# A change to a kernel

A Trainium2 kernel in raw Bass. Each change is traced through the code before it is run; then its result is given, and at the end why.

## The inputs

From the reference program:

~~~python
D_MODEL = 1024
BATCH = 1
SEQ = 512
DEPTH = 2
DEC_BATCH = 8
DEC_SEQ = 1
PAST_LEN = 1024
PAGE_SIZE = 128
N_MIXERS = 2
N_SWA_LAYERS = (DEPTH + 1) // 2
N_SSM_LAYERS = DEPTH // 2
HEAD_DIM = 64
N_HEADS = D_MODEL // HEAD_DIM
N_KV_HEADS = 4
GQA_GROUP = N_HEADS // N_KV_HEADS
WINDOW = 128
ATTN_BLOCK = WINDOW
CACHE_WIN = min(WINDOW, PAST_LEN)
PROMPT_WIN = min(WINDOW, SEQ)
SSM_GROUP = 16
N_SSM_GROUPS = D_MODEL // SSM_GROUP
SSM_STATE = 64
D_FF = 2816
CONV_W = 3
RMS_EPS = 1e-6
DT_MIN = 1e-3
DT_MAX = 1e-1
kernel_name = "swa_sink_s5_convffn_hybrid_step"
F32 = jnp.float32
~~~

The reference program's inputs, by name, type and shape:

~~~text
x_prompt: float32 [1, 512, 1024]
x_sample: float32 [8, 1, 1024]
cache_k: float32 [1, 8, 128, 4, 64]
cache_v: float32 [1, 8, 128, 4, 64]
state_ssm_re: float32 [1, 8, 64, 64]
state_ssm_im: float32 [1, 8, 64, 64]
state_conv: float32 [2, 8, 2, 5632]
norm_mix: float32 [2, 1024]
norm_ffn: float32 [2, 1024]
w_qkv: float32 [1, 1024, 1536]
w_o: float32 [1, 1024, 1024]
q_norm: float32 [1, 64]
k_norm: float32 [1, 64]
sinks: float32 [1, 16]
ssm_a_re: float32 [1, 64, 64]
ssm_a_im: float32 [1, 64, 64]
ssm_log_dt: float32 [1, 64]
ssm_b_re: float32 [1, 64, 64, 16]
ssm_b_im: float32 [1, 64, 64, 16]
ssm_c_re: float32 [1, 64, 16, 64]
ssm_c_im: float32 [1, 64, 16, 64]
ssm_d: float32 [1, 1024]
w_glu: float32 [1, 1024, 2048]
w_up: float32 [2, 1024, 5632]
conv_w: float32 [2, 3, 5632]
conv_b: float32 [2, 5632]
w_down: float32 [2, 2816, 1024]
~~~

## The kernel

This version passes the check below. Parts that the changes do not touch are left out, as marked.

~~~python
import math
from contextlib import ExitStack
import concourse.bass as bass
from concourse import mybir
ALU = mybir.AluOpType
ACT = mybir.ActivationFunctionType
AX = mybir.AxisListType
F32 = mybir.dt.float32
F32R = mybir.dt.float32r
BF16 = mybir.dt.bfloat16
P = 128
D, SEQ, NS = 1024, 512, 8
TOK = SEQ + NS
HALF = TOK // 2
KT = D // P
FF, F2 = 2816, 5632
NPAIR = FF // P // 2
# ... lines 18 to 21 left out
CH = 8
NC = SEQ // CH
GP = GROUPS // 2
JQ = 4
NJ = GP // JQ
# ... lines 27 to 32 stand in the diff
for _l in range(2):
    if _l:
        STAGES.append(("glu", "wglu", 0, 16, KT))
    for _h in range(2):
        STAGES.append((f"up{_l}{_h}", "wup", (_l * 2 + _h) * 2 * NPAIR, 2 * NPAIR, KT))
        STAGES.append((f"dn{_l}{_h}", "wdn", (_l * 2 + _h) * KT, KT, NPAIR))
BASE, _u = {}, 0
for _s in STAGES:
    BASE[_s[0]] = _u
    _u += _s[3]
ORDER = [s[0] for s in STAGES]
INFO = {s[0]: s for s in STAGES}
NORM_OF = {"qkv": 0, "up00": 1, "up10": 3}
PREPARES = {"wo": 1, "dn01": 2, "glu": 3}
# ... lines 47 to 52 left out
def trunk_program(nc, i, o):
    with ExitStack() as ctx:
        sems = {}
        def sem(name):
            if name not in sems:
                sems[name] = ctx.enter_context(nc.semaphore(name))
            return sems[name]
        cur = [(nc.sbuf_base + 63) // 64 * 64]
        def place(name, cols, dt=F32, at=None):
            size = (cols * (2 if dt == BF16 else 4) + 31) // 32 * 32
            off = cur[0] if at is None else at
            if at is None:
                cur[0] += size
            t = nc.alloc_sbuf_tensor_at(name, [P, cols], dt, offset=off)
            return t, off
        x, _ = place("x", KT * TOK)
        w_raw, w_hi, w_lo = [], [], []
        for b in range(2):
            w_raw.append(place(f"w_raw{b}", NPAIR * P)[0])
            w_hi.append(place(f"w_hi{b}", NPAIR * P, F32R)[0])
# ... lines 73 to 80 stand in the diff
        XW = NC + NS + 1
        UW = NC + 2 * NS
        YW = NC + NS
        cur[0] += 4 * (GROUPS * UW + 2 * GP * XW)
        qkvT, _ = place("qkvT", 12 * TOK, at=D1)
        vtok, _ = place("vtok", NB * 256, at=D1 + 48 * TOK)
        vc, _ = place("vc", NS * 256, at=D1 + 48 * TOK + 4096)
        kc, _ = place("kc", NS * 256, at=D0 + 8 * KT * TOK)
        new_rows, _ = place("new_rows", 512, at=D0 + 8 * KT * TOK + 8192)
        probs = [place(f"probs{b}", NB * 256, at=HX + 4096 * b)[0] for b in range(2)]
        probsT = [place(f"probsT{b}", 7 * P, at=HX + 8192 + 3584 * b)[0] for b in range(2)]
        ksT, _ = place("ksT", NS * 2 * P, at=HX + 15360)
        s_st, _ = place("s_st", P, at=HX + 23552)
        s_pr, _ = place("s_pr", P, at=HX + 24064)
        s_pT, _ = place("s_pT", P, at=HX + 24576)
        qk_rms, _ = place("qk_rms", TOK, at=HX + 25088)
        up_row = [place(f"up_row{b}", UCOL, at=D1 + 2112 * b)[0] for b in range(2)]
# ... lines 98 to 103 stand in the diff
        wst, _ = place("wst", GP * 2 * P, at=HX)
        yc = [place(f"yc{b}", CH * P, at=HX + 4 * CH * P * b)[0] for b in range(2)]
        u_in, _ = place("u_in", GROUPS * UW, at=D1)
        xst, _ = place("xst", GP * 2 * XW, at=D1 + 4 * GROUPS * UW)
        hg, _ = place("hg", KT * TOK, at=D1 + 4 * GROUPS * UW)
        z_hi, _ = place("z_hi", KT * TOK, F32R, at=D1)
        z_lo, _ = place("z_lo", KT * TOK, F32R, at=D1 + 4 * GROUPS * UW)
        glu_in = [place(f"glu_in{b}", TOK, at=D0 + 2112 * b)[0] for b in range(2)]
        glu_out, _ = place("glu_out", TOK, at=D0 + 4224)
        ones, _ = place("ones", P)
        head_mean, _ = place("head_mean", 2 * 2 * QK - 2)
        ident, _ = place("ident", P)
        ident16, _ = place("ident16", P, BF16)
        masks, _ = place("masks", 1024, BF16)
        gains, _ = place("gains", 4 * KT)
        qk_gain, _ = place("qk_gain", 2)
        dskip, _ = place("dskip", GROUPS)
        step_sel, _ = place("step_sel", CH)
        rstd_u, _ = place("rstd_u", UW)
        sink, _ = place("sink", HEADS)
        nsink, _ = place("nsink", HEADS)
        sink_row, _ = place("sink_row", 1)
        nsink_row, _ = place("nsink_row", 1)
        eps, _ = place("eps", 1)
        soft, _ = place("soft", 2 * 16)
        s_soft, _ = place("s_soft", 8)
        sq = [place(f"sq{b}", TOK)[0] for b in range(2)]
        sqs, _ = place("sqs", TOK)
        rstd, _ = place("rstd", TOK)
        cw, _ = place("cw", 44 * 3)
        cb, _ = place("cb", 44)
        cbuf, _ = place("cbuf", 2 * 44 * NS)
        pre, _ = place("pre", 44 * NS)
        crow, _ = place("crow", 44 * 10)
        h0, _ = place("h0", 2 * GP * NS)
        ah0, _ = place("ah0", 2 * GP * NS)
        x_fin, _ = place("x_fin", 2 * GP)
        mag8, _ = place("mag8", GP)
        rec, REC = place("rec", JQ * 2 * P)
        ptmp, _ = place("ptmp", 2 * JQ * 64)
        bb, BB = place("bb", 2 * GP * GC)
        cc, CC = place("cc", 2 * GP * GC)
        NL = 9
        pw, _ = place("pw", NL * 2 * 2 * GP)
        ccd, _ = place("ccd", 4 * JQ * 2 * 2 * GC, at=BB)
        rsb = [sq[1], sqs]
        skip_d, _ = place("skip_d", GROUPS * GC, at=REC)
        vrot = [place(f"vrot{b}", JQ * NC, at=REC + 1024 * b)[0] for b in range(2)]
        vtmp = [place(f"vtmp{b}", JQ * NC, at=REC + 2048 + 1024 * b)[0] for b in range(2)]
        zst = [place(f"zst{b}", 2 * JQ * NC, at=CC + 2048 * b)[0] for b in range(2)]
        head_rows, _ = place("head_rows", QK * P, at=D0 + 16384)
        prm, _ = place("prm", 16 * GP, at=D0 + 8192)
        braw, _ = place("braw", 2 * GP * GC, at=D0)
        btmp, _ = place("btmp", 2 * GP * GC, at=D0 + 4096)
        assert cur[0] <= nc.sbuf_usable_end, (cur[0], nc.sbuf_usable_end)
        ps = ctx.enter_context(nc.psum_tensor("ps", [P, 8, 512], F32))
        def scratch(name, shape):
            return nc.dram_tensor(name, shape, F32).ap()
        g_scr = scratch("g_scr", (NJ, P, JQ * 2 * P))
        c_scr = scratch("c_scr", (NJ, P, JQ * 2 * P))
        e_scr = scratch("e_scr", (NJ, P, 2 * JQ * NC))
        h_scr = scratch("h_scr", (D, TOK))
        def tiles(t, k, n=1, w=TOK):
            return t[:, bass.ds(k * w, n * w)]
        def halves(ap):
            return ap.rearrange("p (h n) -> p h n", h=2)
# ... lines 170 to 175 stand in the diff
        sq_done, sqs_done = sem("sq_done"), sem("sqs_done")
        hx_hi_done, hx_ready = sem("hx_hi_done"), sem("hx_ready")
        stat_done, sd_done, rstd_done = sem("stat_done"), sem("sd_done"), sem("rstd_done")
        op_ready, hid_ready = sem("op_ready"), sem("hid_ready")
# ... lines 180 to 182 left out
        silu_done, hid_prod, hid_hi_done = sem("silu_done"), sem("hid_prod"), sem("hid_hi_done")
        crow_done, crow_out = sem("crow_done"), sem("crow_out")
        out_done = sem("out_done")
        n_out = [0]
        def loop(eng, n, first, body):
            for k in range(first):
                body(k)
            with eng.Fori(first, n) as k:
# ... lines 191 to 194 left out
        def by_step(ap):
            return ap.rearrange("p (c s) -> p s c", s=CH)
# ... lines 197 to 199 left out
        def _(sp):
            def load_unit(stage, n):
                name, w, row, _, kt = INFO[stage]
                for b in range(2):
                    u = BASE[stage] + 2 * n + b
                    sp.wait_ge(lo_done, u + 1)
                    src = i[w][bass.ds(row + 2 * n + b, 1)].rearrange("o p c -> (o p) c")
                    sp.dma_start(w_raw[b][:, 0:kt * P], src).then_inc(w_in[b], 16)
            def load_stage(stage, first=0):
                with sp.Fori(first, INFO[stage][3] // 2) as n:
                    load_unit(stage, n)
# ... lines 211 to 256 left out
            store(o["k_prompt"], tiles(qkvT, 8, 2).rearrange("p (k t) -> p k t", k=2)[:, :, SEQ - P:SEQ])
            store(o["v_prompt"], tiles(qkvT, 10, 2).rearrange("p (k t) -> p k t", k=2)[:, :, SEQ - P:SEQ])
# ... lines 259 to 263 left out
            def conv_out(layer):
                sp.wait_ge(crow_done, 44 * (layer + 1))
                store(o["conv_rows"][layer], crow[:])
                store(o["conv_second"][layer], cbuf[:, 44 * NS:2 * 44 * NS])
            sp.wait_ge(sem("scr_out"), 16 * 3 * NJ)
# ... lines 269 to 280 left out
            sp.wait_ge(units_done, BASE["dn01"] + 2)
            for j in range(NJ):
                sp.dma_start(wst[:, j * 1024:(j + 1) * 1024], g_scr[j]).then_inc(sem("g_in"), 16)
            sp.wait_ge(sem("u_zeroed"), 1)
            for k in range(KT):
                if k % 2 == 0:
                    load_unit(*(("dn01", 2 + k // 2) if k < 4 else ("glu", k // 2 - 2)))
                sp.wait_ge(sem("h_done"), k + 1)
                sp.dma_start(h_scr[k * P:(k + 1) * P, :], tiles(hg, k)).then_inc(sem(f"h_out{k % 2}"), 16)
                if k >= 1:
                    u_tile(k - 1)
            def load_step(j):
# ... lines 293 to 297 left out
                sp.dma_start(recs[j % 2][:], c_scr[j]).then_inc(sem(f"c_in{j % 2}"), 16)
            u_tile(KT - 1)
            sp.wait_ge(units_done, BASE["glu"] + 2)
            load_step(0)
            load_step(1)
            for h in range(2):
                sp.wait_ge(sem("rsb_full"), h + 1)
                sp.wait_ge(sem("toep_zeroed"), h + 1)
                for t in range(CH):
                    n, c = GC * (t + 1), CH * h + t
                    sp.dma_start(toep[0:n, c * 512:(c + 1) * 512],
                                 rsb[h][P - n:P, 0:512]).then_inc(sem(f"toep_in{h}"), 16)
            for j in range(2, NJ):
                load_step(j)
            conv_out(0)
            sp.wait_ge(sem("x_fin_done"), NJ)
            sp.wait_ge(sem("v_used"), NJ)
# ... lines 315 to 321 left out
            for s in ("up10", "dn10", "up11", "dn11"):
                load_stage(s)
            conv_out(1)
            for m in range(KT):
                sp.wait_ge(evac, BASE["dn11"] + m + 3)
                store(o["yT"][m * P:(m + 1) * P, :], tiles(x, m))
            sp.wait_ge(out_done, n_out[0])
        @block.gpsimd
        def _(pool):
# ... lines 331 to 337 left out
            def pre_rows():
# ... lines 339 to 344 left out
                after(pool.tensor_tensor(p3, p3, c3[:, 0], ALU.add))
# ... lines 346 to 351 left out
            def cmul(j, o_re, o_im, a_re, a_im, b_re, b_im, n, conj=False):
# ... lines 353 to 357 left out
                after(tt(o_re, t0, t1, ALU.add if conj else ALU.subtract), j)
                after(tt(t0, a_im, b_re, ALU.mult), j)
                after(tt(t1, a_re, b_im, ALU.mult), j)
                after(tt(o_im, t0, t1, ALU.subtract if conj else ALU.add), j)
            def power(level, kind, j, n):
                res = []
                for ri in range(2):
                    at = ((level * 2 + ri) * 2 + kind) * GP
                    res.append(pw[:, bass.ds(at + j * JQ, JQ)].rearrange("p (q o) -> p q o", o=1)
                               .to_broadcast([P, JQ, n]))
                return res
            def tables(j):
                done[0] = start
                base_step = 0
                r5 = rec[:].rearrange("p (q r s c) -> p q r s c", q=JQ, r=2, s=CH)
                r4 = rec[:].rearrange("p (q r n) -> p q r n", q=JQ, r=2)
                def seed(src, s):
                    for ri in range(2):
                        v = src[:, bass.ds(ri * GP * GC + j * JQ * GC, JQ * GC)].rearrange(
                            "p (q c) -> p q c", q=JQ)
                        after(pool.tensor_copy(r5[:, :, ri, s, :], v), j)
                def blk(ri, s, n):
                    return r4[:, :, ri, s * GC:(s + n) * GC]
                seed(bb, CH - 1)
                for lev, dst, src, n in ((0, 6, 7, 1), (1, 4, 6, 2), (2, 0, 4, 4)):
                    pr, pi = power(lev, 0, j, n * GC)
                    cmul(j, blk(0, dst, n), blk(1, dst, n), blk(0, src, n), blk(1, src, n), pr, pi, n * GC)
                pool.dma_start(g_scr[bass.ds(j, 1)].rearrange("o p c -> (o p) c"), rec[:]).then_inc(scr, 16)
                pool.wait_ge(scr, 48 * j + 16)
                seed(cc, 0)
                pr, pi = power(0, 0, j, GC)
                cmul(j, blk(0, 1, 1), blk(1, 1, 1), blk(0, 0, 1), blk(1, 0, 1), pr, pi, GC, True)
                for ri in range(2):
                    after(pool.tensor_copy(r5[:, :, ri, 0, :], r5[:, :, ri, 1, :]), j)
                for lev, dst, src, n in ((0, 1, 0, 1), (1, 2, 0, 2), (2, 4, 0, 4)):
                    pr, pi = power(lev, 0, j, n * GC)
                    cmul(j, blk(0, dst, n), blk(1, dst, n), blk(0, src, n), blk(1, src, n), pr, pi,
                         n * GC, True)
                pool.dma_start(c_scr[bass.ds(j, 1)].rearrange("o p c -> (o p) c"), rec[:]).then_inc(scr, 16)
                pool.wait_ge(scr, 48 * j + 32)
                e4 = rec[:, 0:2 * JQ * NC].rearrange("p (r q c) -> p r q c", r=2, q=JQ)
                for ri, v in enumerate(power(3, 1, j, 1)):
                    after(pool.tensor_copy(e4[:, ri, :, 0:1], v), j)
                for lev in range(6):
                    n = 1 << lev
# ... lines 403 to 405 left out
                pool.dma_start(e_scr[bass.ds(j, 1)].rearrange("o p c -> (o p) c"),
                               rec[:, 0:2 * JQ * NC]).then_inc(scr, 16)
                pool.wait_ge(scr, 48 * j + 48)
                assert done[0] - start == per[0], done[0] - start
            scr = sem("scr_out")
            per[0] = 2 * 4 + 6 * (3 + 1 + 3 + 6)
            for j in range(NJ):
                tables(j)
            done[0] = start + NJ * per[0]
# ... lines 415 to 426 left out
            pool.wait_ge(hid_ready, 2 * NPAIR)
# ... lines 428 to 431 left out
            pool.wait_ge(units_done, BASE["glu"] + 2)
            for h in range(2):
                pool.memset(toep[:, h * CH * 512:(h + 1) * CH * 512], 0.0).then_inc(sem("toep_zeroed"), 1)
# ... lines 435 to 445 left out
            for j in range(NJ):
# ... lines 447 to 455 left out
                after(tt(out[:, :, 0, :], t0, t1, ALU.subtract))
                tt(t0, z[:, 1], e[:, 0], ALU.mult)
                after(tt(t1, z[:, 0], e[:, 1], ALU.mult))
                tt(out[:, :, 1, :], t0, t1, ALU.add).then_inc(sem("x_done"), 1)
# ... lines 460 to 465 left out
        def _(act):
            def split(u, b, kt):
                act.wait_ge(w_in[b], 8 * (u - b) + 16)
                act.wait_ge(units_done, u + 1)
                act.activation(w_hi[b][:, 0:kt * P], w_raw[b][:, 0:kt * P], ACT.Copy).then_inc(hi_done, 1)
            def norm_in(n, k, b, slots=2):
                if not (n == 0 and isinstance(k, int) and k < 2):
                    act.wait_ge(sqs_done, n * KT + k + 1 - slots)
                act.activation(sq[b][:], tiles(x, k), ACT.Square).then_inc(sq_done, 1)
                if n in HX_NORM:
                    act.activation(tiles(hx_hi, k), tiles(x, k), ACT.Copy,
                                   scale=gains[:, bass.ds(n * KT + k, 1)]).then_inc(hx_hi_done, 1)
                if n == 2:
                    g = gains[:, bass.ds(n * KT + k, 1)]
                    act.activation(hg[:, bass.ds(k * TOK, SEQ)].rearrange("p (s c) -> p s c", s=CH),
                                   by_step(x[:, bass.ds(k * TOK, SEQ)]), ACT.Copy, scale=g)
                    act.activation(hg[:, bass.ds(k * TOK + SEQ, NS)], x[:, bass.ds(k * TOK + SEQ, NS)],
                                   ACT.Copy, scale=g).then_inc(sem("h_done"), 1)
            def norm_sd(n):
                act.wait_ge(stat_done, n + 1)
                act.activation(halves(sq[0][:]), misc[0], ACT.Sqrt, bias=eps[:]).then_inc(sd_done, 1)
            def stage(name, work, last_k=None):
                n = INFO[name][3] // 2
                kt = INFO[name][4]
                nxt = ORDER.index(name) + 1
                k_next = STAGES[nxt][4] if nxt < len(STAGES) else None
                def body(it, k):
                    for b in range(2):
                        u = BASE[name] + 2 * it + b
                        waits_norm = name in NORM_OF and isinstance(it, int) and it == 0 and b == 0
                        if waits_norm and name == "qkv":
                            norm_sd(0)
                        if k:
                            split(u + 2, b, k)
                        if waits_norm and name != "qkv":
                            norm_sd(NORM_OF[name])
                        work(it, b, u)
                first = n - 1 if name == "qkv" else 1 if name[:2] == "up" else 0
                for it in range(first):
                    body(it, kt)
                if first < n - 1:
                    with act.Fori(first, n - 1) as it:
                        body(it, kt)
                body(n - 1, k_next)
            act.wait_ge(sem("gains_in"), 16)
            act.wait_ge(sem("eps_set"), 1)
            for k in range(KT):
                act.wait_ge(sem(f"x_in{k // 2 * 2}"), 16)
                norm_in(0, k, k % 2)
# ... lines 515 to 527 left out
            stage("qkv", prepare)
            act.wait_ge(consts_in, 16 * 18)
            for t in range(QK):
                act.wait_ge(evac, BASE["qkv"] + t + 3)
                if t >= 2:
                    act.wait_ge(sem("qk_summed"), t - 1)
                act.activation(sq[t % 2][:], tiles(qkvT, t), ACT.Square).then_inc(sem("qk_sq"), 1)
            act.wait_ge(sem("qk_summed"), QK)
            act.activation(halves(qk_rms[0:2 * QK, :]), ps[0:2 * QK, 4:6, 0:HALF], ACT.Sqrt,
                           bias=eps[0:2 * QK, :]).then_inc(sem("qk_sd"), 1)
            act.wait_ge(sem("v_turned"), 1)
            act.activation(vtok[:].rearrange("p (b c) -> p b c", b=2), ps[:, 0:2, :],
                           ACT.Copy).then_inc(sem("vtok_done"), 1)
            act.wait_ge(sem("ks_turned"), 1)
            act.activation(ksT[:].rearrange("p (b t) -> p b t", t=P)[:, :, 0:P - 1],
                           ps[:, 4:8, :].rearrange("p b (m t) -> p (b m) t", t=P)[:, :, 0:P - 1],
                           ACT.Copy).then_inc(sem("ksT_done"), 1)
# ... lines 545 to 558 left out
            act.activation(s_st[:].rearrange("p (m e g) -> p e m g", e=2, g=4),
                           ps[:, 4:6, 0:64].rearrange("p e (m g) -> p e m g", g=4),
                           ACT.Copy).then_inc(sem("s_st_done"), 1)
# ... lines 562 to 568 left out
            act.activation(s_pT[:], ps[:, 7, 0:P], ACT.Copy).then_inc(sem("s_pT_done"), 1)
            act.wait_ge(sem("s_out"), 1)
            act.activation(op_hi[:].rearrange("p (k t) -> p k t", k=KT)[:, :, SEQ:TOK],
                           ps[:, 5, 0:NS * KT].rearrange("p (n k) -> p k n", n=NS),
                           ACT.Copy).then_inc(sem("o_hi"), 1)
            def attn_turn(a):
# ... lines 575 to 577 left out
                act.activation(probsT[a % 2][:, 0:512], ps[:, 4, :], ACT.Copy).then_inc(sem("pT_act"), 1)
            def attn_out(a):
                if a % 2:
                    act.wait_ge(sem("pv_done"), a + 1)
                    act.activation(tiles(op_hi, a // 2)[:, 0:SEQ], ps[:, 6 + (a // 2) % 2, :],
                                   ACT.Copy).then_inc(sem("o_hi"), 1)
# ... lines 584 to 590 left out
            def residual(n):
                def work(it, b, u):
                    act.wait_ge(evac, u + 3)
                    norm_in(n, 2 * it + b, b)
                return work
            def ffn(layer, half):
                tb = 44 * layer
# ... lines 598 to 604 stand in the diff
                    act.activation(crow[:, bass.ds(t * 10, 10)], up_row[b][:, UCOL - 10:UCOL],
                                   ACT.Copy).then_inc(crow_done, 1)
                    if not (hb == 0 and isinstance(it, int) and it == 0):
                        act.wait_ge(hid_prod, hb + it)
                    act.activation(conv[b][:], up_row[b][:, 2:UCOL], ACT.Identity,
                                   scale=cw[:, bass.ds(t * 3 + 2, 1)],
                                   bias=cb[:, bass.ds(t, 1)]).then_inc(conv_first, 1)
                    if b == 0:
                        if not isinstance(it, int) or it > 0:
                            hid_hi_of(it - 1)
                        act.wait_ge(conv_done, 2 * (hb + it) + 1)
                        if not (hb == 0 and isinstance(it, int) and it == 0):
                            act.wait_ge(hid_prod, hb + it)
                        act.activation(silu_g[:], conv[0][:], ACT.Silu).then_inc(silu_done, 1)
                if layer == 0 and half == 0:
                    act.wait_ge(sem("attn_stored"), 1)
                if layer == 1 and half == 0:
                    act.wait_ge(crow_out, 1)
# ... lines 623 to 629 stand in the diff
            norm_sd(2)
            for j in range(NJ):
                act.wait_ge(sem("resp_done"), j + 1)
                act.activation(wst[:, j * 1024:j * 1024 + 512], ps[:, 2 * (j % 2), :],
                               ACT.Copy).then_inc(sem("wst_act"), 1)
                if j % 4 == 3:
                    h = j // 4
                    act.activation(rsb[h][:, 0:512], ps[:, 6 + h, :], ACT.Copy).then_inc(sem("rsb_done"), 1)
            for j in range(NJ + 1):
                if j >= 1:
                    c0 = (j - 1) * TOK
                    act.wait_ge(sem("z_turned"), j)
                    act.activation(z_hi[:, c0:c0 + SEQ].rearrange("p (c b s) -> p b s c", b=2, s=CH // 2),
                                   turned, ACT.Copy)
                    act.activation(z_hi[:, c0 + SEQ:c0 + TOK], ps[:, 6, 0:NS], ACT.Copy).then_inc(sem("z_hi"), 1)
                if j == NJ:
# ... lines 646 to 649 left out
                for e in range(2):
                    ins = act.activation(
                        yc[j % 2][0:YW, :].rearrange("n (t q f c) -> n q t f c", t=CH, q=JQ, f=2)[:, :, :, e, :],
                        ps[0:YW, 4 + e, :].rearrange("n (q t c) -> n q t c", q=JQ, t=CH),
                        ACT.Gelu_apprx_tanh)
                ins.then_inc(sem("yc_done"), 1)
            def glu(it, b, u):
                if b == 1:
                    act.wait_ge(units_done, u + 3)
                    act.wait_ge(evac, u + 2)
                    act.activation(halves(glu_in[1][:]), acc(1), ACT.Tanh, scale=0.5).then_inc(sem("tanh_done"), 1)
                    act.wait_ge(sem("glu_done"), it + 1)
                    norm_in(3, it, 0, slots=1)
            stage("glu", glu)
# ... lines 664 to 666 left out
        def _(dve):
# ... lines 668 to 673 left out
            def split(u, b, kt):
                dve.wait_ge(hi_done, u + 1)
                dve.tensor_tensor(w_lo[b][:, 0:kt * P], w_raw[b][:, 0:kt * P],
                                  w_hi[b][:, 0:kt * P].bitcast(F32), ALU.subtract).then_inc(lo_done, 1)
            def norm_in(n, k, b, first=False):
                dve.wait_ge(sq_done, n * KT + k + 1)
                if first:
                    dve.tensor_copy(sqs[:], sq[b][:]).then_inc(sqs_done, 1)
                else:
                    dve.wait_ge(sqs_done, n * KT + k)
                    dve.tensor_tensor(sqs[:], sqs[:], sq[b][:], ALU.add).then_inc(sqs_done, 1)
                if n in HX_NORM:
                    dve.wait_ge(hx_hi_done, HX_NORM[n] * KT + k + 1)
                    dve.scalar_tensor_tensor(tiles(hx_lo, k), tiles(x, k), gains[:, bass.ds(n * KT + k, 1)],
                                             tiles(hx_hi, k).bitcast(F32), ALU.mult,
                                             ALU.subtract).then_inc(hx_ready, 1)
# ... lines 690 to 693 left out
            def stage(name, take, work=None):
                n = INFO[name][3] // 2
                kt = INFO[name][4]
                nxt = ORDER.index(name) + 1
                k_next = STAGES[nxt][4] if nxt < len(STAGES) else None
                def body(it, k):
                    for b in range(2):
                        u = BASE[name] + 2 * it + b
                        waits_norm = name in NORM_OF and isinstance(it, int) and it == 0 and b == 0
                        if waits_norm:
                            if name != "qkv":
                                split(u + 2, b, k)
                            norm_rstd(NORM_OF[name])
                        if take:
                            take(it, b, u)
                        if k and (not waits_norm or name == "qkv"):
                            split(u + 2, b, k)
                        if work:
                            work(it, b, u)
                first = n - 1 if name == "qkv" else 1 if name[:2] == "up" or name in PREPARES else 0
                for it in range(first):
                    body(it, kt)
                if first < n - 1:
                    with dve.Fori(first, n - 1) as it:
                        body(it, kt)
                body(n - 1, k_next)
            dve.memset(eps[:], EPS).then_inc(sem("eps_set"), 1)
            dve.sem_inc(lo_done, 2)
            dve.sem_inc(evac, 2)
# ... lines 723 to 812 left out
            def qkv(it, b, u):
                dve.wait_ge(units_done, u + 3)
                dve.tensor_tensor(halves(tiles(qkvT, 2 * it + b)), acc(b), halves(rstd[:]),
                                  ALU.mult).then_inc(evac, 1)
# ... lines 817 to 822 left out
            for t in range(QK):
                dve.wait_ge(sem("qk_spread"), t + 1)
                g = 0 if t < 8 else 1
                stt(halves(tiles(qkvT, t)), halves(tiles(qkvT, t)), qk_gain[:, g:g + 1], misc[t % 2], ALU.mult,
# ... lines 827 to 830 left out
            dve.tensor_copy(ksT[:].rearrange("p (n k t) -> p n k t", n=NS, k=2)[:, :, :, P - 1:P],
                            tiles(qkvT, 8, 2).rearrange("p (k t o) -> p t k o", k=2, o=1)[:, SEQ:TOK]
# ... lines 833 to 842 left out
            def attn_norm(a):
# ... lines 844 to 846 left out
                after(tt(s[:, 8:12], s[:, 8:12], s[:, 12:16], ALU.add))
# ... lines 848 to 859 left out
            after(tt(s_soft[:, 4:5], s_soft[:, 2:3], s_soft[:, 3:4], ALU.add))
# ... lines 861 to 865 left out
            tt(op_lo[:].rearrange("p (k t) -> p k t", k=KT)[:, :, SEQ:TOK], sc,
               op_hi[:].bitcast(F32).rearrange("p (k t) -> p k t", k=KT)[:, :, SEQ:TOK],
               ALU.subtract).then_inc(op_ready, 1)
# ... lines 869 to 873 left out
            def attn_out(a):
                if a % 2:
                    j = a // 2
                    dve.wait_ge(sem("o_hi"), j + 2)
                    tt(tiles(op_lo, j)[:, 0:SEQ], ps[:, 6 + j % 2, :], tiles(op_hi, j)[:, 0:SEQ].bitcast(F32),
                       ALU.subtract).then_inc(op_ready, 1)
# ... lines 880 to 888 left out
            def residual(name, n=None):
                def take(it, b, u):
                    m = 2 * it + b
                    dve.wait_ge(units_done, u + 3)
                    tt(halves(tiles(x, m)), acc(b), halves(tiles(x, m)), ALU.add).then_inc(evac, 1)
                def work(it, b, u):
                    if n is not None:
                        dve.wait_ge(evac, u + 3)
                        norm_in(n, 2 * it + b, b, isinstance(it, int) and it == 0 and b == 0)
                stage(name, take, work)
            def ffn(layer, half):
                hb = (2 * layer + half) * NPAIR
                if half == 0:
                    dve.wait_ge(sem("pre_done"), layer + 1)
                    if layer == 0:
                        dve.wait_ge(sem("attn_stored"), 1)
                    for b in range(2):
                        ins = dve.memset(up_row[b][:, 0:2], 0.0)
                    after(ins)
# ... lines 908 to 915 stand in the diff
                    if not (hb == 0 and isinstance(it, int) and it == 0):
                        dve.wait_ge(conv_first, n - 1)
                        dve.wait_ge(conv_done, n - 1)
                    tt(halves(up_row[b][:, 2:UCOL]), acc(b), halves(rstd[:]), ALU.mult).then_inc(evac, 1)
                def work(it, b, u):
                    t = 2 * it + b + 22 * half
                    n = 2 * (hb + it) + b
                    dve.wait_ge(evac, u + 3)
                    dve.wait_ge(conv_first, n + 1)
                    c = conv[b]
                    stt(c[:, 0:SEQ], up_row[b][:, 0:SEQ], cw[:, bass.ds(t * 3, 1)], c[:, 0:SEQ],
                        ALU.mult, ALU.add).then_inc(conv_part, 1)
                    tt(c[:, SEQ:TOK], c[:, SEQ:TOK], pre[:, bass.ds(t * NS, NS)], ALU.add)
                    dve.wait_ge(conv_part, n + 1)
                    stt(c[:, 0:SEQ], up_row[b][:, 1:1 + SEQ], cw[:, bass.ds(t * 3 + 1, 1)], c[:, 0:SEQ],
                        ALU.mult, ALU.add).then_inc(conv_done, 1)
                    if b == 0:
                        if not isinstance(it, int) or it > 0:
                            hid_lo_of(it - 1)
                    else:
                        dve.wait_ge(silu_done, hb + it + 1)
                        dve.wait_ge(conv_done, n + 1)
                        if not (hb == 0 and isinstance(it, int) and it == 0):
                            dve.wait_ge(hid_ready, hb + it)
# ... lines 940 to 946 stand in the diff
            tt(skip_d[:].rearrange("p (g c) -> p g c", c=GC),
               dskip[:].rearrange("p (g o) -> p g o", o=1).to_broadcast([P, GROUPS, GC]),
               ident[:, P - GC:P].rearrange("p (o c) -> p o c", o=1).to_broadcast([P, GROUPS, GC]),
               ALU.mult).then_inc(sem("skip_made"), 1)
            sel = rstd_u[:, NS:NS + NC]
            per_step = rstd[:, 0:SEQ].rearrange("p (c s) -> p s c", s=CH)
            u3 = u_in[:].rearrange("p (g c) -> p g c", g=GROUPS)
            def scale_u(k):
                v = u3[:, CH * k:CH * (k + 1), :]
                tt(v, v, rstd_u[:].rearrange("p (o c) -> p o c", o=1).to_broadcast([P, CH, UW]),
                   ALU.mult).then_inc(sem("u_ready"), 1)
            for j in range(NJ):
# ... lines 959 to 968 left out
                if j == 4:
# ... lines 970 to 972 left out
                    for s in range(1, CH):
                        after(stt(sel, per_step[:, s], step_sel[:, s:s + 1], sel, ALU.mult, ALU.add))
                if j >= 5:
                    dve.wait_ge(sem("u_in"), 16 * (CH + 2) * KT)
                    scale_u(j - 5)
                if j % 4 == 3:
# ... lines 979 to 981 left out
                    tt(rsb[h][:, 0:512], rsb[h][:, 0:512], skip_d[:, h * 512:(h + 1) * 512],
                       ALU.add).then_inc(sem("rsb_full"), 1)
# ... lines 984 to 986 left out
            def z_part(j):
# ... lines 988 to 991 left out
                tt(z_lo[:, c0:c0 + SEQ].rearrange(in_steps, b=2, s=CH // 2), turned,
                   z_hi[:, c0:c0 + SEQ].bitcast(F32).rearrange(in_steps, b=2, s=CH // 2), ALU.subtract)
                tt(z_lo[:, c0 + SEQ:c0 + TOK], ps[:, 6, 0:NS],
                   z_hi[:, c0 + SEQ:c0 + TOK].bitcast(F32), ALU.subtract).then_inc(op_ready, 1)
            a4 = ah0[:].rearrange("p (r q n) -> p r q n", r=2, q=GP)
            for j in range(NJ):
# ... lines 998 to 1006 left out
                after(tt(vr[0], vt[0], vt[1], ALU.add))
                tt(vt[0], v[1][:, :, 0:NC], e[:, 0], ALU.mult)
                after(tt(vt[1], v[0][:, :, 0:NC], e[:, 1], ALU.mult))
                after(tt(vr[1], vt[0], vt[1], ALU.subtract))
                for ri in range(2):
                    ins = tt(a4[:, ri, JQ * j:JQ * (j + 1), :], v[ri][:, :, NC:NC + NS],
                             a4[:, ri, JQ * j:JQ * (j + 1), :], ALU.add)
# ... lines 1014 to 1016 left out
                for ri in range(2):
                    for q in range(JQ):
                        at = (ri * JQ + q) * NC
                        ins = dve.tensor_tensor_scan(
                            zst[b][:, at:at + NC],
                            mag8[:, JQ * j + q:JQ * j + q + 1].to_broadcast([P, NC]),
                            vrot[ri][:, q * NC:(q + 1) * NC], 0.0, ALU.mult, ALU.add)
# ... lines 1024 to 1027 left out
            for j in range(NJ - 3, NJ):
                z_part(j)
            def glu(it, b, u):
                dve.wait_ge(units_done, u + 3)
                if b == 0:
                    dve.tensor_copy(halves(glu_in[0][:]), acc(0)).then_inc(evac, 1)
                    dve.wait_ge(evac, u + 3)
                else:
                    dve.wait_ge(sem("tanh_done"), it + 1)
                    stt(glu_out[:], glu_in[1][:], 1.0, glu_in[0][:], ALU.add, ALU.mult).then_inc(evac, 1)
                    dve.wait_ge(evac, u + 3)
                    stt(tiles(x, it), glu_out[:], 0.5, tiles(x, it), ALU.mult, ALU.add).then_inc(sem("glu_done"), 1)
                    dve.wait_ge(sem("glu_done"), it + 1)
                    norm_in(3, it, 0, isinstance(it, int) and it == 0)
            stage("glu", None, glu)
# ... lines 1043 to 1045 left out
        def _(pe):
            def unit(stage, n, b, hi, lo, kwait=None):
                kt = INFO[stage][4]
                u = BASE[stage] + 2 * n + b
                pe.wait_ge(lo_done, u + 3)
                pe.wait_ge(evac, u + 1)
                for k in range(kt):
                    if kwait:
                        pe.wait_ge(kwait[0], kwait[1] + k + 1)
                    wh, wl = w_hi[b][:, k * P:(k + 1) * P], w_lo[b][:, k * P:(k + 1) * P]
                    for h in range(2):
                        c0 = k * TOK + h * HALF
                        xh, xl = hi[:, c0:c0 + HALF], lo[:, c0:c0 + HALF]
                        out = ps[:, 2 * b + h, 0:HALF]
                        pe.matmul(out, wh, xh, start=(k == 0), stop=False)
# ... lines 1061 to 1066 stand in the diff
                    ins = pe.matmul(misc[0][:, h], ones[:], sqs[:, h * HALF:(h + 1) * HALF],
                                    start=True, stop=True)
                ins.then_inc(stat_done, 1)
            def stage(name, hi, lo, ready):
                if name == "qkv":
                    norm_stat(0)
                unit(name, 0, 0, hi, lo, ready)
                if name in NORM_OF and name != "qkv":
                    norm_stat(NORM_OF[name])
                unit(name, 0, 1, hi, lo)
                with pe.Fori(1, INFO[name][3] // 2) as n:
                    for b in range(2):
                        unit(name, n, b, hi, lo)
            pe.sem_inc(units_done, 2)
            pe.wait_ge(consts_in, 16 * 18)
            stage("qkv", hx_hi, hx_lo, (hx_ready, 0))
            pe.wait_ge(sd_done, 1)
            for t in range(QK):
                pe.wait_ge(sem("qk_sq"), t + 1)
                for h in range(2):
                    ins = pe.matmul(ps[0:2 * QK, 4 + h, 0:HALF],
                                    head_mean[:, 2 * (QK - 1 - t):2 * (QK - 1 - t) + 2 * QK],
                                    sq[t % 2][:, h * HALF:(h + 1) * HALF], start=(t == 0), stop=(t == QK - 1))
                ins.then_inc(sem("qk_summed"), 1)
            def spread(t):
# ... lines 1092 to 1094 left out
                for h in range(2):
                    ins = pe.matmul(misc[t % 2][:, h], head_rows[0:2 * QK, t * P:(t + 1) * P],
                                    qk_rms[0:2 * QK, h * HALF:(h + 1) * HALF], start=True, stop=True)
# ... lines 1098 to 1101 left out
            pe.wait_ge(evac, BASE["wo"] + 2)
# ... lines 1103 to 1121 left out
            def scores(a):
# ... lines 1123 to 1130 left out
                for bank in range(2):
                    pe.matmul(ps[:, 2 * b + bank, :], ident16[:], masks[:, bank * 512:(bank + 1) * 512],
                              start=True, stop=False, skip_group_check=True)
                    for blk in (2 * bank, 2 * bank + 1):
# ... lines 1135 to 1137 left out
                        ins = pe.matmul(ps[:, 2 * b + bank, c1 - w:c1],
                                        qkvT[r, (4 * p + g) * TOK + blk * P:(4 * p + g) * TOK + (blk + 1) * P],
                                        qkvT[r, (8 + p) * TOK + k0 * P:(8 + p) * TOK + k0 * P + w],
                                        start=False, stop=(blk % 2 == 1), skip_group_check=True)
# ... lines 1142 to 1207 left out
                if a + 2 < HEADS:
                    scores(a + 2)
                pv(a)
# ... lines 1211 to 1219 stand in the diff
                g4 = wst[:, j * 1024:(j + 1) * 1024].rearrange("p (q r n) -> p q r n", q=JQ, r=2)
                if j == 0:
                    pe.wait_ge(sem("g_in"), 16 * NJ)
# ... lines 1223 to 1251 left out
            def outputs(j):
                pe.wait_ge(sem(f"c_in{j % 2}"), 16 * (j // 2 + 1))
                pe.wait_ge(sem("x_done"), j + 1)
                if j == 0:
                    pe.wait_ge(sem("toep_in0"), 16 * CH)
                    pe.wait_ge(sem("x_seeded"), 1)
                    pe.wait_ge(sem("rsb_done"), 2)
                if j == NJ // 2:
                    pe.wait_ge(sem("toep_in1"), 16 * CH)
# ... lines 1261 to 1263 left out
                t3 = toep[:].rearrange("p (h t g c) -> p h t g c", h=2, t=CH, c=GC)
# ... lines 1265 to 1277 left out
            def turn_outputs(j):
# ... lines 1279 to 1281 left out
                for t in range(CH):
# ... lines 1283 to 1285 left out
            pe.wait_ge(sem("wst_act"), NJ)
            pe.wait_ge(sem("wst_dve"), NJ)
            for j in range(NJ + 3):
                if j < NJ:
                    states_in(j)
                if j >= 3:
                    turn_outputs(j - 3)
                if 2 <= j < NJ + 2:
# ... lines 1294 to 1302 stand in the diff
    from concourse import mybir as _mybir
    from concourse.bass_utils import run_bass_kernel_spmd as _run
    a = {k: np.asarray(v) for k, v in inputs.items()}
    f = a["x_prompt"].dtype
# ... lines 1307 to 1314 left out
    d["wup"] = a["w_up"].reshape(2, KT, P, 2, 2 * NPAIR, P).transpose(0, 4, 3, 2, 1, 5).reshape(-1, P, KT * P)
    d["wdn"] = a["w_down"].reshape(2, 2, NPAIR, P, KT, P).transpose(0, 1, 4, 3, 2, 5).reshape(-1, P, NPAIR * P)
# ... lines 1317 to 1331 left out
    d["dskip"] = np.tile(a["ssm_d"][0].reshape(GROUPS, GC).T, (CH, 1))
    d["step_sel"] = np.kron(np.eye(CH), np.ones((GC, 1))).astype(f)
# ... lines 1334 to 1351 left out
    arrays, ins, res = {}, {}, {}
# ... lines 1353 to 1355 left out
        ins[name] = nc.dram_tensor(f"in_{name}", v.shape, _mybir.dt.from_np(v.dtype), kind="ExternalInput").ap()
# ... lines 1357 to 1372 left out
~~~

## The check

Each version is built for the chip and then run in the instruction-level simulator with its race detector on. The run must end, and the outputs must be finite and agree with the reference within bounds. A version can fail by a data race, a semaphore race, a deadlock, NaN or inf, wrong values, a read of memory that it has not written, or a refusal by the build. The simulator fills memory that was never written with NaN and refuses most reads of bytes that still belong to an earlier tile.

## Change 1, to the kernel above

~~~diff
--- before.py
+++ after.py
@@ -27,6 +27,10 @@
 EPS = 1e-6
 SCALE = HD ** -0.5
 UCOL = 2 + TOK
+LA = 86
+LC = HALF - LA
+WA, WC = HALF + LA, 2 * LC
+WX = 2 * WA + WC
 MAGIC = 12582912.0
 PI = math.pi
 STAGES = [("qkv", "wqkv", 0, 12, KT), ("wo", "wo", 0, 8, KT)]
@@ -73,8 +77,7 @@
             w_lo.append(place(f"w_lo{b}", NPAIR * P, F32R)[0])
         hx_hi, HX = place("hx_hi", KT * TOK, F32R)
         hx_lo, _ = place("hx_lo", KT * TOK, F32R)
-        hid_hi, D0 = place("hid_hi", NPAIR * TOK, F32R)
-        hid_lo, _ = place("hid_lo", NPAIR * TOK, F32R)
+        hid_x, D0 = place("hid_x", NPAIR * WX, F32R)
         op_hi, _ = place("op_hi", KT * TOK, F32R, at=D0)
         op_lo, _ = place("op_lo", KT * TOK, F32R, at=D0 + 4 * KT * TOK)
         D1 = cur[0]
@@ -98,6 +101,7 @@
         conv = [place(f"conv{b}", TOK, at=D1 + 4224 + 2112 * b)[0] for b in range(2)]
         silu_g, _ = place("silu_g", TOK, at=D1 + 8448)
         hid, _ = place("hid", TOK, at=D1 + 10560)
+        lo_part = [place(f"lo_part{b}", TOK, at=D1 + 12672 + 2112 * b)[0] for b in range(2)]
         toep, _ = place("toep", CH * GROUPS * GC, at=D0)
         recs = [place(f"recs{b}", JQ * 2 * P, at=D0 + 32768 + 4096 * b)[0] for b in range(2)]
         rots = [place(f"rots{b}", 2 * JQ * NC, at=D0 + 40960 + 2048 * b)[0] for b in range(2)]
@@ -170,6 +174,14 @@
         def acc(u):
             return ps[:, 2 * u:2 * u + 2, 0:HALF]
         misc = [ps[:, 4:6, 0:HALF], ps[:, 6:8, 0:HALF]]
+        def hid_row(k):
+            return hid_x[:, bass.ds(k * WX, WX)]
+        def hid_hi(k):
+            return hid_row(k)[:, 0:2 * WA].rearrange("p (h n) -> p h n", h=2)[:, :, 0:HALF]
+        def hid_lo_near(k):
+            return hid_row(k)[:, 0:2 * WA].rearrange("p (h n) -> p h n", h=2)[:, :, HALF:WA]
+        def hid_lo_far(k):
+            return hid_row(k)[:, 2 * WA:WX].rearrange("p (h n) -> p h n", h=2)
         w_in = [sem("w_in0"), sem("w_in1")]
         hi_done, lo_done = sem("w_hi_done"), sem("w_lo_done")
         units_done, evac = sem("units_done"), sem("evac")
@@ -598,7 +610,7 @@
                 hb = (2 * layer + half) * NPAIR
                 def hid_hi_of(it):
                     act.wait_ge(hid_prod, hb + it + 1)
-                    act.activation(tiles(hid_hi, it), hid[:], ACT.Copy).then_inc(hid_hi_done, 1)
+                    act.activation(hid_hi(it), halves(hid[:]), ACT.Copy).then_inc(hid_hi_done, 1)
                 def up(it, b, u):
                     t = 2 * it + b + 22 * half
                     act.wait_ge(evac, u + 3)
@@ -623,7 +635,18 @@
                     act.wait_ge(conv_in, 96)
                 stage(f"up{layer}{half}", up)
                 hid_hi_of(NPAIR - 1)
-                stage(f"dn{layer}{half}", residual(2) if (layer, half) == (0, 1) else (lambda it, b, u: None))
+                def down(it, b, u):
+                    act.wait_ge(units_done, u + 3)
+                    act.wait_ge(evac, u + 1)
+                    part = halves(lo_part[b][:])
+                    act.activation(part[:, :, 0:LA], ps[:, 2 * b:2 * b + 2, HALF:WA],
+                                   ACT.Copy).then_inc(sem("near_copied"), 1)
+                    act.activation(part[:, :, LA:HALF], ps[:, 4 + b, 0:WC].rearrange("p (h n) -> p h n", h=2),
+                                   ACT.Copy).then_inc(sem("lo_copied"), 1)
+                    if (layer, half) == (0, 1):
+                        act.wait_ge(evac, u + 3)
+                        norm_in(2, 2 * it + b, b)
+                stage(f"dn{layer}{half}", down)
             stage("wo", residual(1))
             ffn(0, 0)
             ffn(0, 1)
@@ -908,8 +931,9 @@
                 def hid_lo_of(it):
                     dve.wait_ge(hid_hi_done, hb + it + 1)
                     dve.wait_ge(hid_prod, hb + it + 1)
-                    tt(tiles(hid_lo, it), hid[:], tiles(hid_hi, it).bitcast(F32),
-                       ALU.subtract).then_inc(hid_ready, 1)
+                    hi, h2 = hid_hi(it).bitcast(F32), halves(hid[:])
+                    tt(hid_lo_near(it), h2[:, :, 0:LA], hi[:, :, 0:LA], ALU.subtract)
+                    tt(hid_lo_far(it), h2[:, :, LA:HALF], hi[:, :, LA:HALF], ALU.subtract).then_inc(hid_ready, 1)
                 def take(it, b, u):
                     n = 2 * (hb + it) + b
                     dve.wait_ge(units_done, u + 3)
@@ -940,7 +964,20 @@
                         tt(hid[:], silu_g[:], c[:], ALU.mult).then_inc(hid_prod, 1)
                 stage(f"up{layer}{half}", take, work)
                 hid_lo_of(NPAIR - 1)
-                residual(f"dn{layer}{half}", 2 if (layer, half) == (0, 1) else None)
+                def add_down(it, b, u):
+                    m = 2 * it + b
+                    units = 8 * (2 * layer + half) + m
+                    dve.wait_ge(units_done, u + 3)
+                    dve.wait_ge(sem("near_copied"), units + 1)
+                    tt(halves(tiles(x, m)), acc(b), halves(tiles(x, m)), ALU.add).then_inc(sem("hi_added"), 1)
+                    dve.wait_ge(sem("lo_copied"), units + 1)
+                    dve.wait_ge(sem("hi_added"), units + 1)
+                    tt(tiles(x, m), lo_part[b][:], tiles(x, m), ALU.add).then_inc(evac, 1)
+                def next_norm(it, b, u):
+                    if (layer, half) == (0, 1):
+                        dve.wait_ge(evac, u + 3)
+                        norm_in(2, 2 * it + b, b, isinstance(it, int) and it == 0 and b == 0)
+                stage(f"dn{layer}{half}", add_down, next_norm)
             residual("wo", 1)
             ffn(0, 0)
             ffn(0, 1)
@@ -1061,6 +1098,31 @@
                         pe.matmul(out, wh, xl, start=False, stop=False)
                         ins = pe.matmul(out, wl, xh, start=False, stop=(k == kt - 1))
                 ins.then_inc(units_done, 1)
+            def down_unit(stage, n, b, kwait=None):
+                kt = INFO[stage][4]
+                u = BASE[stage] + 2 * n + b
+                pe.wait_ge(lo_done, u + 3)
+                pe.wait_ge(evac, u + 1)
+                for k in range(kt):
+                    if kwait:
+                        pe.wait_ge(kwait[0], kwait[1] + k + 1)
+                    wh, wl = w_hi[b][:, k * P:(k + 1) * P], w_lo[b][:, k * P:(k + 1) * P]
+                    row = hid_x[:, k * WX:(k + 1) * WX]
+                    for h in range(2):
+                        pe.matmul(ps[:, 2 * b + h, 0:WA], wh, row[:, h * WA:(h + 1) * WA],
+                                  start=(k == 0), stop=False, skip_group_check=True)
+                    pe.matmul(ps[:, 4 + b, 0:WC], wh, row[:, 2 * WA:WX],
+                              start=(k == 0), stop=(k == kt - 1), skip_group_check=True)
+                    for h in range(2):
+                        ins = pe.matmul(ps[:, 2 * b + h, 0:HALF], wl, row[:, h * WA:h * WA + HALF],
+                                        start=False, stop=(k == kt - 1), skip_group_check=True)
+                ins.then_inc(units_done, 1)
+            def down_stage(name, ready):
+                down_unit(name, 0, 0, ready)
+                down_unit(name, 0, 1)
+                with pe.Fori(1, INFO[name][3] // 2) as n:
+                    for b in range(2):
+                        down_unit(name, n, b)
             def norm_stat(n):
                 pe.wait_ge(sqs_done, KT * (n + 1))
                 for h in range(2):
@@ -1211,9 +1273,9 @@
             pe.wait_ge(op_ready, 9)
             stage("wo", op_hi, op_lo, (op_ready, 1))
             stage("up00", hx_hi, hx_lo, (hx_ready, KT))
-            stage("dn00", hid_hi, hid_lo, (hid_ready, 0))
+            down_stage("dn00", (hid_ready, 0))
             stage("up01", hx_hi, hx_lo, None)
-            stage("dn01", hid_hi, hid_lo, (hid_ready, NPAIR))
+            down_stage("dn01", (hid_ready, NPAIR))
             norm_stat(2)
             pe.wait_ge(evac, BASE["glu"] + 2)
             for j in range(NJ):
@@ -1294,9 +1356,9 @@
                     outputs(j - 2)
             stage("glu", z_hi, z_lo, (op_ready, 9))
             stage("up10", hx_hi, hx_lo, (hx_ready, 2 * KT))
-            stage("dn10", hid_hi, hid_lo, (hid_ready, 2 * NPAIR))
+            down_stage("dn10", (hid_ready, 2 * NPAIR))
             stage("up11", hx_hi, hx_lo, None)
-            stage("dn11", hid_hi, hid_lo, (hid_ready, 3 * NPAIR))
+            down_stage("dn11", (hid_ready, 3 * NPAIR))
 def kernel(**inputs):
     import numpy as np
     import concourse.bacc as _bacc
~~~

### Trace

1. The hunks, in order.
- Constants: HALF=260, LA=86, LC=174, WA=346, WC=348, WX=1040.
- `hid_hi` and `hid_lo` become one F32R tensor `hid_x` of NPAIR*WX columns at D0.
- New `lo_part[b]`, TOK columns each, at D1+12672+2112b.
- Views `hid_hi(k)`, `hid_lo_near(k)`, `hid_lo_far(k)` of one row.
- ACT `hid_hi_of` writes the two hi segments.
- ACT `down` copies PSUM banks 2b, 2b+1 (columns 260:346) and bank 4+b (columns 0:348) to `lo_part[b]`, incrementing `near_copied` and `lo_copied`. It also calls `norm_in(2, ...)` for dn01.
- DVE `hid_lo_of` makes two subtractions.
- DVE `add_down` makes two adds into `x`, with `hi_added` and `evac`.
- PE `down_unit` makes five matmuls per k, into banks 2b, 2b+1 and 4+b.
- The four dn stages call `down_stage`.

2. Space. The old size was 2×11×520×4 = 45760 bytes and the new one is 11×1040×4 = 45760. D1 and all later offsets stay. `lo_part[0]` covers D1+12672..14752 and `lo_part[1]` covers D1+14784..16864. `hid` ends at D1+10560+2080 = 12640, so there is no overlap with it.

3. Row layout. Columns 0:260 are hi half 0, 260:346 near-lo half 0, 346:606 hi half 1, 606:692 near-lo half 1, 692:866 far-lo half 0, and 866:1040 far-lo half 1. All 1040 columns have a writer. The near subtraction has no increment of its own. `hid_ready` sits on the far subtraction behind it in the VectorE queue, which the Trainium skill, PSUM — Partial Sum Buffer, calls strict FIFO. The earlier `hid_lo` write followed waits on `hid_hi_done` and `hid_prod`, and both new writes follow the same two.

4. Arithmetic. Bank 2b+h columns 0:260 hold wh·hi + wl·hi, and columns 260:346 hold wh·lo for tokens 0:86 of half h. Bank 4+b holds wh·lo for tokens 86:260 of both halves. ACT places these at `part[:, :, 0:LA]` and `part[:, :, LA:HALF]`, in token order, so `tiles(x, m)` receives all three products. Widths 346, 348 and 260 are even and at most 512. At k=0, `start=True` covers columns 0:346 first, and the `wl` matmul with `start=False` then adds onto bits just set. The values are right if the order holds.

5. Counters. BASE is qkv 0, wo 12, up00 20, dn00 42, up01 50, dn01 72, glu 80, up10 96, dn10 118, up11 126, dn11 148. `units = 8*(2*layer+half)+m` runs 0..31, and each of `near_copied`, `lo_copied` and `hi_added` gets one increment per dn unit. The first wait is for 1, dn01 m=3 waits for 12, and the last waits for 32. `evac` still gets one increment per unit. Can `lo_copied` run ahead of DVE's wait? ACT's copy for unit u+1 needs `units_done >= u+4` and `evac >= u+2`, which can come before `add_down(u)` ends. The count then exceeds `units+1`, but it comes from one engine in order, so the increment that meets the wait is unique.

6. Can DVE and ACT read banks 2b, 2b+1 together? `acc(b)` is read only after `dve.wait_ge(sem("near_copied"), units + 1)`, and ACT's second copy reads bank 4+b only. PE rewrites these banks for unit u+2 after `pe.wait_ge(evac, u + 1)`, which for that unit is `evac >= u+3`. That increment is on the second add of unit u, behind `near_copied`, `hi_added` and `lo_copied`. All three banks are released by it.

7. `lo_part[b]` reuse. ACT's write for unit u follows `act.wait_ge(evac, u + 1)`, the increment of the add of unit u−2 that read it. The range overlaps `qkvT` (D1..D1+24960), `u_in` and `z_hi`. The first write, u=42, follows `units_done >= 45`, after PE's attention work, and ACT has passed `attn_stored` for the stores. For dn10, `units_done >= 121` follows PE's glu reads of `z_hi`. For the zeroing and loading of `u_in`, some of the waits before `u_zeroed` are in lines left out. The tile loads follow `h_done >= k+2` (the last one `h_done >= 8`), with u_tile's body left out. These are not decided here.

8. Banks 4 and 5 are new targets for PE in the dn stages, and they are also `misc[0]`. In up00 `norm_stat(1)` writes them and ACT's `norm_sd(1)` reads them. DVE's `norm_rstd` precedes `take` for unit 20, and dn00's first write waits `evac >= 43`, so that use is over. The up10/dn10 pair behaves the same way. After dn00, up01 has no norm. dn10 and dn11 are followed by no `norm_stat`.

9. After dn01, PE runs `norm_stat(2)`, which waits `sqs_done >= 24` and writes banks 4 and 5. Has ACT's copy of bank 5 for u=79 finished? `sqs_done` 24 comes from DVE `norm_in(2, 7, 1)`, which follows `dve.wait_ge(evac, u + 3)` = 82, the add that waited `lo_copied >= 16`. The printed wait closes this, and PE's own matmuls complete in order.

10. Deadlock among the new waits? ACT `body` runs `split(u+2, b)`, which waits `units_done >= u+3`, then `down(u)`. DVE runs `add_down(u)`, then `split(u+2)`, then `next_norm`. For u=72: PE ends and `units_done` = 75. ACT splits 74 and copies, DVE adds and `evac` = 75. ACT's `norm_in` waits `sqs_done >= 15`, which already holds, and squares. DVE's split needs `hi_done >= 75`, given earlier. For m=7 ACT waits `sqs_done >= 22`, given by DVE at m=5. PE unit 73 needs `lo_done >= 76` and `evac >= 74`, both from earlier trips. No cycle appears.

11. Removed waits. ACT's `residual(2)` held `act.wait_ge(evac, u + 3)`, which `down` retains before `norm_in`. `hg` starts at D1+4×64×80 = D1+20480, above `lo_part`. DVE's `take` held `units_done >= u+3`, which is retained. The two adds on `x` are split by `hi_added`. The store of `yT` waits `evac >= 148+m+3`, now on the second add, which completes `x`.

12. `hid_x` rewritten across stages. ACT's `hid_hi_of(0)` in up01 runs at it=1, after `act.wait_ge(evac, u + 3)` for u=52, so every dn00 unit has been read out. Row 0 overlaps `op_hi` at D0, whose reads by wo end before up00's evacuations. DVE's `hid_lo_of` follows `hid_hi_done`.

13. Neighbours and legality. ACT's two copies write disjoint columns of `lo_part[b]`. DVE's two subtractions write disjoint columns and read `hid` and hi. Each add takes at most one PSUM input. All accessed types are 4 bytes wide. Inside `Fori`, the index `k*WX` is a `bass.ds` offset followed by static slices. The moving operands `row[:, h*WA:(h+1)*WA]` are F32R, written through F32R views. The Trainium skill does not say what `skip_group_check` tests. It is set on all five matmuls, whose flags step 4 found consistent.

14. Weighing. No fault follows from the printed lines. The riskiest new access is PE's write to banks 4 and 5, which are shared with `misc[0]`. It is closed by `pe.wait_ge(evac, u + 1)` within a stage and by `pe.wait_ge(sqs_done, KT * (n + 1))` after dn01. What remains is the overlap of `lo_part` with the `u_in` zeroing, some of whose waits are left out; if they track PE's units rather than `evac`, a data race would result. The forecast is a pass, with a data race as the next possibility.

Verdict before the run: it passes the check (chance of passing: 70 in 100).

### Result

The version failed with a data race.

~~~text
RaceCondition: Single-core race (core 0)
WRITE(lo_part0_81) without proper synchronization with prior op WRITE(u_in_91) which is Pool instruction #730, but this WRITE is only synchronized with Pool instructions through #719.
Prior Instruction I-2174 :  PL Memset wait:S[crow_done]>=44 out=[dt.float32@u_in_91_set:[[5120, 128], [80, 64], [1, 8]]] mode=Const constant=0 
Current Instruction I-3014 : ACT Activation wait:S[evac]>=R[Activation_tmp_3011] out=[dt.float32@lo_part0_81_set:[[520, 128], [260, 2], [1, 86]]] in=[dt.float32@ps_set+260:[[4096, 128], [512, 2], [1, 86]], 0, 1, 0] func=ActivationFunctionType.Copy  update:S[near_copied]++1
~~~

## Trying a fix

Steps 7 and 14 left this open: I-3014 is ACT's near copy into `lo_part[0]` (D1+12672), while Pool's memset of `u_in` (D1..D1+20480) waits only `crow_done` 44, already reached after up01. `u_tile` fills those bytes during dn01 too, so dn01 needs other bytes; the `wst` tail serves once its last load is delayed.

~~~diff
--- before.py
+++ after.py
@@ -103,4 +103,5 @@
         hid, _ = place("hid", TOK, at=D1 + 10560)
         lo_part = [place(f"lo_part{b}", TOK, at=D1 + 12672 + 2112 * b)[0] for b in range(2)]
+        lo_tail = [place(f"lo_tail{b}", TOK, at=HX + 28672 + 2112 * b)[0] for b in range(2)]
         toep, _ = place("toep", CH * GROUPS * GC, at=D0)
         recs = [place(f"recs{b}", JQ * 2 * P, at=D0 + 32768 + 4096 * b)[0] for b in range(2)]
@@ -292,5 +293,5 @@
             load_unit("dn01", 1)
             sp.wait_ge(units_done, BASE["dn01"] + 2)
-            for j in range(NJ):
+            for j in range(NJ - 1):
                 sp.dma_start(wst[:, j * 1024:(j + 1) * 1024], g_scr[j]).then_inc(sem("g_in"), 16)
             sp.wait_ge(sem("u_zeroed"), 1)
@@ -302,4 +303,5 @@
                 if k >= 1:
                     u_tile(k - 1)
+            sp.dma_start(wst[:, (NJ - 1) * 1024:NJ * 1024], g_scr[NJ - 1]).then_inc(sem("g_in"), 16)
             def load_step(j):
                 if j >= 2:
@@ -639,5 +641,6 @@
                     act.wait_ge(units_done, u + 3)
                     act.wait_ge(evac, u + 1)
-                    part = halves(lo_part[b][:])
+                    parts = lo_tail if (layer, half) == (0, 1) else lo_part
+                    part = halves(parts[b][:])
                     act.activation(part[:, :, 0:LA], ps[:, 2 * b:2 * b + 2, HALF:WA],
                                    ACT.Copy).then_inc(sem("near_copied"), 1)
@@ -973,5 +976,6 @@
                     dve.wait_ge(sem("lo_copied"), units + 1)
                     dve.wait_ge(sem("hi_added"), units + 1)
-                    tt(tiles(x, m), lo_part[b][:], tiles(x, m), ALU.add).then_inc(evac, 1)
+                    parts = lo_tail if (layer, half) == (0, 1) else lo_part
+                    tt(tiles(x, m), parts[b][:], tiles(x, m), ALU.add).then_inc(evac, 1)
                 def next_norm(it, b, u):
                     if (layer, half) == (0, 1):
~~~

`lo_tail` ends at HX+32864, inside the 33280 bytes of `hx_hi` and `hx_lo`, whose reads end with up01. It overlaps only the last `wst` slice, now loaded after `h_done` 8, which follows dn01's last add. `g_in` still totals 16*NJ, and the printed waits before the moved load need nothing from it. dn00, dn10 and dn11 keep `lo_part`. Left-out lines using HX, or a later hidden fault, remain the risk; a pass is likely. Chance of passing: 85 in 100.

The patched version passed the check.

The run confirms that the race is gone and the outputs agree; the patched version was not run on a chip. The patch cures the fault and keeps the whole change. It gives up the early load of the last `wst` slice. The cause's "waits only `crow_done` 44" is too strong: `pool.wait_ge(hid_ready, 2 * NPAIR)` is also printed, likely before the memset. That `u_tile` fills `u_in` rests on its left-out body.

## Why change 1 failed

The rule comes from the message: two engines' writes to the same bytes need a semaphore chain between them. Before the change `hid` ended at D1+12640, and no printed tensor but `u_in` was written above it in this range during dn01. A chip could be harmed too (not run): the Trainium skill, Trainium Architecture — The Big Picture, calls unsynced access to the same memory a real hazard.

The trace in hindsight. Step 7 saw the overlap with `u_in` and stopped at "These are not decided here". Step 14 then said "No fault follows from the printed lines", which left room for unseen waits that hold the zeroing until dn01 ends. The printed SP loop excludes that. `sp.wait_ge(sem("u_zeroed"), 1)` stands before `load_unit(*(("dn01", 2 + k // 2) ...`, so the zeroing cannot wait for units 76 to 79, which write `lo_part` inside `u_in`. `u_tile(k - 1)` is issued in the same loop, so `u_in` is likely being filled during dn01.

Step 14 named waits that "track PE's units" as the way to a race, but a race needs no such wait. The wait in the message counts ACT's copies of `crow`, and the printed `pool.wait_ge(hid_ready, 2 * NPAIR)` counts DVE's `hid_ready`; both counts are reached without any dn01 unit.

To carry over. When a new buffer is placed with `at=` over bytes that a later phase's tensor owns, find when that tensor is first zeroed or loaded, and compare it with every stage that uses the new buffer. If that wait is not visible, bound it by what waits on its semaphore: a fill that gates a stage's own weight loads happens before that stage ends.
